# A change to a kernel

A Trainium2 kernel in Tile. Each change is traced through the code before it is run; then its result is given, and at the end why.

## The inputs

From the reference program:

~~~python
D_MODEL = 1024
BATCH = 1
SEQ = 1024
DEPTH = 1
DEC_BATCH = 1
DEC_SEQ = 32
PAST_LEN = 512
CHUNK = 64
N_META = 16
Q_BLOCK = 128
SB_HEADS = 8
SB_HEAD_DIM = 64
SB_WIDTH = SB_HEADS * SB_HEAD_DIM
HG_HEADS = 4
HG_HEAD_DIM = 128
HG_WIDTH = HG_HEADS * HG_HEAD_DIM
D_FF = 2816
EPS = 1e-6
IN_SPLITS = [SB_WIDTH, SB_WIDTH, SB_WIDTH, HG_WIDTH, HG_WIDTH, HG_WIDTH, HG_WIDTH, D_MODEL, D_MODEL]
N_IN = sum(IN_SPLITS)
kernel_name = 'streaming_stickbreak_hgrn2_macaron'
_drawn_inputs = setup_inputs
def setup_inputs(seed: int = 0) -> dict:
    key = jax.random.key(seed)
    ks = jax.random.split(key, 32)
    nrm = lambda k, s, sc: jax.random.normal(k, s, jnp.float32) * sc
    gain = lambda k, s: 1.0 + 0.02 * jax.random.normal(k, s, jnp.float32)
    L_cache = N_META + PAST_LEN
    return {
        'x_prompt': nrm(ks[0], (BATCH, SEQ, D_MODEL), 1.0),
        'x_sample': nrm(ks[1], (DEC_BATCH, DEC_SEQ, D_MODEL), 1.0),
        'cache_sb_k': nrm(ks[2], (DEPTH, DEC_BATCH, L_cache, SB_HEADS, SB_HEAD_DIM), 1.0),
        'cache_sb_v': nrm(ks[3], (DEPTH, DEC_BATCH, L_cache, SB_HEADS, SB_HEAD_DIM), 1.0),
        'state_hgrn': nrm(ks[4], (DEPTH, DEC_BATCH, HG_HEADS, HG_HEAD_DIM, HG_HEAD_DIM), 0.5),
        'meta_tokens': nrm(ks[5], (N_META, D_MODEL), 1.0),
        'ffn1_norm': gain(ks[6], (DEPTH, D_MODEL)),
        'ffn1_w_gate': nrm(ks[7], (DEPTH, D_MODEL, D_FF), D_MODEL ** -0.5),
        'ffn1_w_up': nrm(ks[8], (DEPTH, D_MODEL, D_FF), D_MODEL ** -0.5),
        'ffn1_w_down': nrm(ks[9], (DEPTH, D_FF, D_MODEL), D_FF ** -0.5),
        'mix_norm': gain(ks[10], (DEPTH, D_MODEL)),
        'w_in': nrm(ks[11], (DEPTH, D_MODEL, N_IN), D_MODEL ** -0.5),
        'b_gate': nrm(ks[12], (DEPTH, 2 * D_MODEL), 0.02),
        'hg_lb_logits': nrm(ks[13], (DEPTH + 1, HG_WIDTH), 0.1),
        'hg_out_norm': gain(ks[14], (DEPTH, HG_WIDTH)),
        'w_branch_a': nrm(ks[15], (DEPTH, SB_WIDTH, D_MODEL), SB_WIDTH ** -0.5),
        'w_branch_b': nrm(ks[16], (DEPTH, HG_WIDTH, D_MODEL), HG_WIDTH ** -0.5),
        'w_out': nrm(ks[17], (DEPTH, D_MODEL, D_MODEL), D_MODEL ** -0.5),
        'ffn2_norm': gain(ks[18], (DEPTH, D_MODEL)),
        'ffn2_w_gate': nrm(ks[19], (DEPTH, D_MODEL, D_FF), D_MODEL ** -0.5),
        'ffn2_w_up': nrm(ks[20], (DEPTH, D_MODEL, D_FF), D_MODEL ** -0.5),
        'ffn2_w_down': nrm(ks[21], (DEPTH, D_FF, D_MODEL), D_FF ** -0.5),
        'final_norm': gain(ks[22], (D_MODEL,)),
    }
def setup_inputs(seed=0):
    import zlib
    import numpy as np
    out = dict(_drawn_inputs(seed))
    spreads = {}
    factors = {'ffn1_norm': 5.47,
     'b_gate': 22.554,
     'hg_out_norm': 64.0,
     'ffn2_norm': 8.0,
     'final_norm': 7.965,
     'cache_sb_k': 8.0,
     'cache_sb_v': 6.738}
    for name, (base, spread) in spreads.items():
        noise = np.random.default_rng([zlib.crc32(name.encode()), seed]).standard_normal(out[name].shape)
        drawn = base * np.exp(spread * noise) if base else spread * noise
        out[name] = __import__('jax').numpy.asarray(drawn.astype(out[name].dtype))
    for name, factor in factors.items():
        out[name] = (out[name] * factor).astype(out[name].dtype)
    return out
~~~

## The kernel

This version passes the check below. Parts that the changes do not touch are left out, as marked.

~~~python
from contextlib import ExitStack
import numpy as np
import concourse.bass as bass
import concourse.tile as tile
from concourse import mybir
from concourse._compat import with_exitstack
F32 = mybir.dt.float32
F32R = mybir.dt.float32r
BF16 = mybir.dt.bfloat16
AF = mybir.ActivationFunctionType
ALU = mybir.AluOpType
AX = mybir.AxisListType
P = 128
D = 1024
KC = D // P
N_META = 16
SEQ = 1024
NS = 32
T = N_META + SEQ + NS
SAMP0 = N_META + SEQ
TT = ((0, 400), (400, 384), (784, 288))
TD = ((16, 384), (400, 384), (784, 288))
TW = 400
QW = T // 4
QW2 = (T - N_META) // 4
SLOTS = (3, 3, 2)
PLACES = ((0, 0, 0), (1, 0, 0), (1, 1, 0), (0, 1, 0), (0, 0, 1), (1, 0, 1), (1, 1, 1), (0, 1, 1))
NAMES = ("B11", "T3", "B21", "T2", "T4", "T1", "B22")
D_FF = 2816
FC = D_FF // P
# ... lines 31 to 39 left out
GW = 384
LEVELS = (64, 32, 16, 8, 4, 2, 1)
NF = len(LEVELS) - 1
def _constants():
    ident = np.eye(P, dtype=np.float32)
    ones = np.ones((P, P), np.float32)
# ... lines 46 to 51 left out
        same = (s[:, None] // (2 * L)) == (s[None, :] // (2 * L))
# ... lines 53 to 55 left out
    masks.append(np.eye(BL, dtype=np.float32))
    masks = np.tile(np.stack(masks, 1).reshape(BL, NF * BL), (4, 1))
    return np.ascontiguousarray(
        np.concatenate([ident, ones, causal, sample, masks], 1))
C_ID, C_ON, C_CA, C_SM, C_HG, C_END = 0, 128, 256, 384, 416, 416 + NF * BL
BANKS = {"mm": 2, "z": 4, "tr": 1, "o": 1}
def rev(ap):
    last = ap.ap[-1]
    return bass.AP(ap.tensor, ap.offset + (last[1] - 1) * last[0],
                   [list(x) for x in ap.ap[:-1]] + [[-last[0], last[1]]])
@with_exitstack
def tile_encoder_step(ctx, tc, x_prompt, x_sample, cache_k, cache_v, state_hgrn, meta_tokens,
                      ffn1_norm, ffn1_w_gate, ffn1_w_up, ffn1_w_down, mix_norm, w_in, b_gate,
                      hg_lb_logits, hg_out_norm, w_branch_a, w_branch_b, w_out,
                      ffn2_norm, ffn2_w_gate, ffn2_w_up, ffn2_w_down, final_norm, const,
                      y_prompt, y_sample, o_pk, o_pv, o_phg, o_sk, o_sv, o_shg):
    nc = tc.nc
    V, A, G = nc.vector, nc.scalar, nc.gpsimd
    class InOrder:
        on, last = False, None
        def queue(self, made):
            if self.on:
                if self.last is not None:
                    tc.add_manual_dep(made.ins, self.last.name, order, reason="order")
                self.last = made.ins
            return made
        def matmul(self, *args, **more):
            return self.queue(nc.tensor.matmul(*args, **more))
        def transpose(self, *args, **more):
            return self.queue(nc.tensor.transpose(*args, **more))
    PE = InOrder()
    table = {"set": None, "used": []}
    order = mybir.DependencyInfo(mybir.DependencyClass.NoSync, mybir.DependencyReason.DATA)
    def functions(name):
        load = A.preload_act_table_set(name).ins
# ... lines 91 to 93 left out
    def act(out, in_, func, **more):
        i = A.activation(out, in_, func, **more).ins
        tc.add_manual_dep(i, table["set"].name, order, reason="table")
        table["used"].append(i)
    base = ctx.enter_context(tc.tile_pool(name="base", bufs=1))
    wp = ctx.enter_context(tc.tile_pool(name="wp", bufs=3))
    banks = {}
    def psum(kind):
        if "pool" in banks:
            banks.pop("pool").__exit__(None, None, None)
# ... lines 104 to 106 left out
    dram = ctx.enter_context(tc.tile_pool(name="dram", bufs=1, space=bass.MemoryType.DRAM))
    psum("singles")
    rot = [0]
    def bank(tag=None, rotate=False):
        if rotate:
            tag = ("mm", "z", "mm", "z", "tr", "z", "o", "z")[rot[0] % 8]
            rot[0] += 1
        return banks["of"].tile([P, 512], F32, tag=tag, name=f"ps_{tag}", bufs=BANKS[tag])
    def two_banks(tag):
        return banks["of"].tile([P, 2, 512], F32, tag=tag, name=tag, bufs=2 if tag == "pu" else 1)
# ... lines 117 to 123 left out
    ones = cst[:, C_ON:C_ON + P]
    gains = base.tile([P, 3, KC], F32, name="gains")
    nc.gpsimd.dma_start(gains[:, 0, :], ffn1_norm[0].rearrange("(k p) -> p k", p=P))
# ... lines 127 to 133 left out
    class Wide:
        def __init__(self, tag, dt):
            self.tiles = [base.tile([P, KC, max(n, SLOTS[j] * QW // 2)], dt, tag=f"{tag}{j}", name=f"{tag}{j}")
                          for j, (_, n) in enumerate(TT)]
        def __getitem__(self, key):
            p, k, s = key
            for tile_, (t0, n) in zip(self.tiles, TT):
# ... lines 141 to 144 left out
    def weights(parts, own=None):
        raw = wp.tile([P, D], F32, tag="raw", name="raw", bufs=2)
        n = 0
        for src, k in parts:
            m = src.shape[-1]
            dst = raw[:, n:n + k * m]
            if k > 1:
                nc.sync.dma_start(dst.rearrange("p (k m) -> p k m", k=k),
                                  src.rearrange("(k p) m -> p k m", p=P))
            else:
                nc.sync.dma_start(dst, src)
            n += k * m
        if own is None:
            hi = wp.tile([P, D], F32R, tag="whi", name="whi")
            lo = wp.tile([P, D], F32R, tag="wlo", name="wlo")
        else:
            hi, lo = own()
        A.activation(hi, raw, AF.Copy)
        V.tensor_tensor(lo, raw, hi.bitcast(F32), op=ALU.subtract)
        return hi, lo
    mark = [None]
    def products(ps, n, terms):
        last = len(terms) - 1
        for j, (wh, wl, xh, xl) in enumerate(terms):
            PE.matmul(ps[:, :n], wh, xh, start=(j == 0), stop=False)
            PE.matmul(ps[:, :n], wh, xl, start=False, stop=False)
            mark[0] = PE.matmul(ps[:, :n], wl, xh, start=False, stop=(j == last)).ins
    def ktile(w, k):
        return w[:, k * P:(k + 1) * P]
    def split(dst_h, dst_l, src):
        A.activation(dst_h, src, AF.Copy)
        V.tensor_tensor(dst_l, src, dst_h.bitcast(F32), op=ALU.subtract)
    width = [TW]
    homes = {"junk": ("ms", 1), "diag": ("ys", 1)}
    def temp(pool, tag, bufs=2):
        tag, bufs = homes.get(tag, (tag, bufs))
        return pool.tile([P, width[0]], F32, tag=tag, name=f"t_{tag}", bufs=bufs)
    def normalise(pool, srcs, xh, xl, j, R, t0, n):
        s = slice(t0, t0 + n)
        for k in range(KC):
            g = gains[:, j, k:k + 1]
            A.activation(xh[:, k, s], srcs[k], AF.Copy, scale=g)
            V.scalar_tensor_tensor(xl[:, k, s], srcs[k], g, xh[:, k, s].bitcast(F32),
                                   op0=ALU.mult, op1=ALU.subtract)
        tots = []
        for first, last, eng in ((0, 5, G), (5, KC, V)):
            tot = temp(pool, "ys" if tots else "ms", 1)
            A.activation(tot[:, :n], srcs[first], AF.Square)
            for k in range(first + 1, last):
                sq = temp(pool, "sq")
                A.activation(sq[:, :n], srcs[k], AF.Square)
                eng.tensor_tensor(tot[:, :n], tot[:, :n], sq[:, :n], op=ALU.add)
            tots.append(tot)
        def finish():
            ps = bank(rotate=True)
            PE.matmul(ps[:, :n], ones, tots[0][:, :n], start=True, stop=False)
            PE.matmul(ps[:, :n], ones, tots[1][:, :n], start=False, stop=True)
# ... lines 202 to 210 stand in the diff
        y = pool.tile([P, width[0]], F32, tag="ys", name="ys", bufs=1)[:, :n]
        A.activation(ms, ps[:, :n], AF.Identity, scale=1.0 / D, bias=epsb)
        act(y, ms, AF.Ln)
        act(y, y, AF.Exp, scale=-0.5)
        eng.tensor_tensor(ms, ms, y, op=ALU.mult)
        eng.tensor_tensor(ms, ms, y, op=ALU.mult)
        eng.tensor_scalar(ms, ms, -0.5, 1.5, op0=ALU.mult, op1=ALU.add)
        eng.tensor_tensor(R[:, s], y, ms, op=ALU.mult)
    def chunks(acc, t0, n):
        return [acc[:, k, t0:t0 + n] for k in range(KC)]
    def silu(out, in_):
        if table["name"] != "silu_and_others":
            functions("silu_and_others")
        act(out, in_, AF.Silu)
    x1_dram = dram.tile([P, KC, T], F32, name="x1_dram")
    gate_dram = dram.tile([16, P, T], F32, name="gate_dram")
    x0_dram = dram.tile([P, KC, T], F32, name="x0_dram")
    x2_dram = dram.tile([P, KC, T], F32, name="x2_dram")
    mid_dram = [dram.tile([FC // 2, P, 2, 7, 2, qw], F32, name=f"mid{j}_dram") for j, qw in enumerate((QW, QW2))]
    bg = base.tile([P, 16], F32, name="bg")
    hgn = base.tile([P, HG], F32, name="hgn")
    lg = base.tile([P, 2, HG], F32, name="lg")
    def constants():
        nc.sync.dma_start(cst2, const[:, C_CA:])
        for j, g in ((1, mix_norm), (2, ffn2_norm)):
            nc.sync.dma_start(gains[:, j, :], g[0].rearrange("(k p) -> p k", p=P))
        nc.sync.dma_start(bg, b_gate[0].rearrange("(k p) -> p k", p=P))
# ... lines 238 to 240 left out
    def slots(tag, j, dt, n=None, qw=QW):
        n = SLOTS[j] if n is None else n
        return base.tile([P, n, 4, qw], dt, tag=f"{tag}{j}", name=f"{tag}{j}s")
    def product(ps, w, x, first):
        wh, wl = w
        xh, xl = x
        n = xh.shape[-1]
        for k in range(4):
            for j, (a, b) in enumerate(((wh, xh), (wh, xl), (wl, xh))):
                mark[0] = PE.matmul(ps[:, :n], ktile(a, k), b[:, k, :], start=(first and k == 0 and j == 0),
                                    stop=(k == 3 and j == 2), skip_group_check=True).ins
    class Seven:
        def __init__(self, pool, t0, qw, w_gate, w_up, mids, tags, homes):
            self.pool, self.t0, self.qw, self.w_gate, self.w_up, self.tags = pool, t0, qw, w_gate, w_up, tags
            self.mids, self.homes = mids, homes
            self.B, self.X, self.ahead = {}, {}, {}
            self.gs, self.later, self.groups = [], [], 0
            self.stages = ["R", "st", "s", "s", "R", "st", "s"]
        def tile(self, name, shape, dt=F32):
            tag, bufs = self.tags[name]
            return self.pool.tile(shape, dt, tag=tag, name=name, bufs=bufs)
        def where(self, g, th, b):
            c = self.t0 + (2 * b + th) * self.qw
            return g[:, c:c + self.qw]
        def send(self, i, gs):
            def part(c, th):
                return gs[c][:, self.t0:].rearrange("p (b t n) -> p b t n", b=2, t=2)[:, :, th]
            def away(name, v, left=None, right=None):
                def work():
                    if left is not None:
                        V.tensor_tensor(v, left, right, op=ALU.subtract)
                    at = self.stages.pop(0) if i == FC // 2 - 1 else ("R", "st")[len(self.later) % 2]
                    shape = [P, 2, 2, self.qw]
                    if at == "R":
                        st = base.tile(shape, F32R, tag="R", name="st")
                    elif at == "st":
                        st = self.pool.tile(shape, F32R, tag="st", name="st", bufs=1)
                    else:
                        st = self.tile(at, shape, F32R)
                    split(st[:, :, 0], st[:, :, 1], v)
                    nc.gpsimd.dma_start(self.mids[i, :, :, NAMES.index(name)], st.bitcast(F32))
                self.later.append(work)
            b11, b12, b21, b22 = (part(c, th) for c in range(2) for th in range(2))
            away("B11", b11)
            away("T1", b11, b12, b11)
            away("B21", b21)
            away("T3", b12, b22, b12)
            away("B22", b22)
            away("T2", b22, b22, b11)
            away("T4", b21, b21, b22)
        def tick(self):
            self.groups += 1
            if self.later and self.groups % 2:
# ... lines 294 to 303 stand in the diff
                b, th = divmod(q, 2)
                pss = []
                for wh, wl in (gw, uw):
                    ps = bank(rotate=True)
                    for kh in range(2):
# ... lines 309 to 314 stand in the diff
            self.gs.append(g)
            if len(self.gs) == 2:
                self.send(0, self.gs)
        def spare(self):
            return [self.tile("raw2", [P, D], F32R) for _ in range(2)]
        def hilo(self, raw, n):
            h = wp.tile([P, D], F32R, tag="whi", name="whi")
            l = wp.tile([P, D], F32R, tag="wlo", name="wlo")
            split(h[:, :n], l[:, :n], raw)
            return [(h[:, x:x + 512], l[:, x:x + 512]) for x in range(0, n, 512)]
        def unit(self, w, i, gs, gate):
            qw, where, hilo, X = self.qw, self.where, self.hilo, self.X
            raws = []
            for x in range(2):
                raw = self.tile("raw2", [P, D]) if x else wp.tile([P, D], F32, tag="raw", name="raw", bufs=2)
                c = 2 * i + x
                nc.sync.dma_start(raw.rearrange("p (k m) -> p k m", k=KC),
                                  w[0][:, c * P:(c + 1) * P].rearrange("(k p) m -> p k m", p=P))
                raws.append(raw)
            a11, a12, a21, a22 = (r[:, x:x + 512] for r in raws for x in (0, 512))
            A11, A12 = hilo(raws[0], D)
            sa = self.tile("S", [P, D])
            s2, s1 = sa[:, :512], sa[:, 512:]
            V.tensor_tensor(s1, a21, a22, op=ALU.add)
# ... lines 339 to 345 left out
            def out(c, th, b, part, ps):
                to = where(gs[c], th, b)
                if gate:
                    if part is not None:
                        V.tensor_tensor(to, part, ps[:, :qw], op=ALU.add)
                    silu(to, ps[:, :qw] if part is None else to)
                else:
                    if part is not None:
                        V.tensor_tensor(part, part, ps[:, :qw], op=ALU.add)
                    V.tensor_tensor(to, ps[:, :qw] if part is None else part, to, op=ALU.mult)
            parts = [self.tile("s", [P, 4, qw]) for b in range(2)]
            x, y, z = {}, {}, {}
            def first(b):
                x[b] = bank(rotate=True)
                product(x[b], A11, X["B11", b], True)
                A.activation(parts[b][:, 0], x[b][:, :qw], AF.Copy)
            def second(b):
                z[b] = bank(rotate=True)
# ... lines 364 to 368 left out
            def fourth(b):
                y[b] = bank(rotate=True)
# ... lines 371 to 381 left out
            steps = first, second, third, fourth, fifth, sixth, seventh
# ... lines 383 to 391 left out
        def rest(self):
            for i in range(1, FC // 2):
                gs = [self.tile("g", [P, T]) for _ in range(2)]
                self.unit(self.w_gate, i, gs, True)
                self.unit(self.w_up, i, gs, False)
                while self.later:
                    self.later.pop(0)()
                self.send(i, gs)
        class Home:
            def __init__(self, ff, i):
                self.ff, self.i, self.at = ff, i, {}
            def load(self, b):
                ff, j = self.ff, self.i % 3
                tag, n = ((("xh0", 6), ("xh1", 6)), (("xl0", 6), ("xl1", 6)), (("xh2", 4), ("xl2", 4)))[j][b]
                t = base.tile([P, n, 2, ff.qw], F32R, tag=tag, name=f"u_{tag}")
                nc.sync.dma_start(t.bitcast(F32), ff.mids[self.i, :, b, 0:n])
                for x in range(n):
                    self.at[NAMES[x], b] = t[:, x]
            def load_rest(self):
                ff, j = self.ff, self.i % 3
                x = 6 if j < 2 else 4
                for tag, bufs in ff.homes[j]:
                    t = ff.pool.tile([P, 2, 2, ff.qw], F32R, tag=tag, name=f"u_{tag}", bufs=bufs)
                    nc.sync.dma_start(t.bitcast(F32), ff.mids[self.i, :, :, x])
# ... lines 416 to 424 left out
        def lanes(self, w, which, own=None):
            raw = wp.tile([P, D], F32, tag="raw", name="raw", bufs=2)
# ... lines 427 to 432 left out
            else:
                for l, (k, m) in enumerate(which):
# ... lines 435 to 438 left out
            ah, al = [self.tile(own[0] if own else "g", [P, 3, 2, P], F32R) for _ in range(2)]
            split(ah[:, 0], al[:, 0], a11)
            split(ah[:, 1], al[:, 1], a12)
            split(ah[:, 2], al[:, 2], a22)
            s = self.tile("S", [P, 4, 2, P])
            V.tensor_tensor(s[:, 2], a21, a22, op=ALU.add)
# ... lines 445 to 447 left out
            if own and own[1]:
                sh, sl = [self.tile(own[1], [P, 4, 2, P], F32R) for _ in range(2)]
            else:
                sh = wp.tile([P, 4, 2, P], F32R, tag="whi", name="whi")
                sl = wp.tile([P, 4, 2, P], F32R, tag="wlo", name="wlo")
            split(sh, sl, s)
            out = {name: (ah[:, x], al[:, x]) for x, name in enumerate(("A11", "A12", "A22"))}
            out.update({name: (sh[:, x], sl[:, x]) for x, name in enumerate(("S3", "S2", "S1", "S4"))})
            return out
        def down(self, w, resid, final, after, early):
            qw, last = self.qw, FC // 2 - 1
            accs = [slots("acc", j, F32, None, qw) for j in range(3)]
            self.acc = acc = [accs[m // 3][:, m % 3] for m in range(KC)]
            begun = set()
            class Job:
                def __init__(job, units, mp, b=None):
                    job.units, job.mp, job.b, job.done = units, mp, b, None
                def tile(job, tag):
                    return two_banks(tag) if job.b is None else bank("o" if tag == "pf" else "z")
                def at(job, ps):
                    return ps[:, :, :qw] if job.b is None else ps[:, :qw]
                def product(job, ps, a, x, first):
                    for b in range(2) if job.b is None else (job.b,):
                        to = ps[:, b, :qw] if job.b is None else ps[:, :qw]
                        for u, (unit, W, lane) in enumerate(job.units):
                            (wh, wl), v = W[a], unit.at[x, b]
                            for j, (p, q) in enumerate(((wh, 0), (wh, 1), (wl, 0))):
                                mark[0] = PE.matmul(to, p[:, lane], v[:, q], start=(first and u == 0 and j == 0),
                                                    stop=(u == len(job.units) - 1 and j == 2),
                                                    skip_group_check=True).ins
# ... lines 478 to 512 left out
            def run(jobs):
# ... lines 514 to 519 left out
                before = None
                for job in jobs:
# ... lines 522 to 534 left out
                    before = job
# ... lines 536 to 557 left out
            ahead = self.lanes(w, ((0, 0), (1, 0)), ("raw2", None))
# ... lines 559 to 592 left out
    with tc.tile_pool(name="f1", bufs=2) as pool:
        ff = Seven(pool, 0, QW, ffn1_w_gate, ffn1_w_up, mid_dram[0],
                   dict(g=("g", 4), s=("s", 2), S=("S", 2), raw2=("raw2", 2)),
                   ((("xe2", 1),), (("xe3", 1),), (("xe0", 1), ("xe1", 1), ("st", 1))))
        B, X = ff.B, ff.X
        def f32s(tag, bufs=2):
# ... lines 599 to 622 left out
        R = base.tile([P, T], F32, tag="R", name="R")
        functions("silu_and_others")
        def scales(tiles):
# ... lines 626 to 628 left out
            for j, xt in enumerate(tiles):
                for h in range(2):
                    junk = temp(pool, "junk")
                    A.activation(junk.bitcast(BF16)[:, :512], xt[:, h * 512:(h + 1) * 512], AF.Square,
                                 accum_out=ss[:, h, j:j + 1])
            ms, y, r1 = ss[:, 0, :m], ss[:, 1, :m], ss[:, 2, :m]
# ... lines 635 to 653 left out
        hi, lo = ([slots(tag, j, F32R) for j in range(3)] for tag in ("xh", "xl"))
        def kept(x):
            return hi[x // 3][:, x % 3], lo[x // 3][:, x % 3]
        B.update({key: kept(x) for x, key in enumerate(PLACES)})
        plain = [slots("acc", j, F32, 3) for j in range(2)]
        last = [extra(j, F32) for j in range(2)]
        def value(kh, th, b):
            return last[b] if (kh, th) == (1, 0) else plain[b][:, {(0, 0): 0, (0, 1): 1, (1, 1): 2}[kh, th]]
        def columns(q):
            b, th = divmod(q, 2)
# ... lines 664 to 678 left out
        def sums(b):
# ... lines 680 to 682 left out
            if b == 0:
                free = slots("acc", 2, F32R)
# ... lines 685 to 692 left out
            free = slots("acc", b, F32R)
# ... lines 694 to 723 left out
        homes.update(sq=("S", 2))
        def early1():
            fed["w"] = weights([(w_in[0][:, COL_ZF:COL_ZF + P], KC)])
        def after1(b):
            if "R" not in fed:
                fed.update(xh=big("xh", F32R), xl=big("xl", F32R), R=base.tile([P, T], F32, tag="R", name="R"))
# ... lines 730 to 736 left out
        waiting.pop(0)()
# ... lines 738 to 740 left out
        xh, xl, R = xh1, xl1, R1
        def project(col, evac, tiles=TT):
            project_all([(col, evac)], tiles)
        def project_all(units, tiles=TT, rotate=False, between=None, ahead=()):
            ws = list(ahead) + [weights([(w_in[0][:, col:col + P], KC)]) for col, _ in units[len(ahead):]]
# ... lines 746 to 761 left out
        def zf_unit(h):
            def evac(ps, t0, n):
# ... lines 764 to 766 left out
                if not waiting:
# ... lines 768 to 773 left out
        PE.on = True
        project_all([zf_unit(h) for h in range(3)], TT, True, lambda: waiting and waiting.pop(0)(),
                    [fed["w"]])
        PE.on, PE.last = False, None
# ... lines 778 to 789 left out
    with tc.tile_pool(name="hg", bufs=1) as pool:
# ... lines 791 to 848 left out
        def decays(f, kg, q, r0, wr, wf):
# ... lines 850 to 859 left out
            ms = [m]
# ... lines 861 to 898 left out
            last = None
# ... lines 900 to 903 left out
            if wr > wf:
# ... lines 905 to 910 left out
                last = by_block[32][:, wf // 32:wf // 32 + 1]
# ... lines 912 to 915 left out
        for h in range(HG):
            qs, ivs, ims = heads.pop(h)
            S = None
            for g, (t0, n) in enumerate(TT):
# ... lines 920 to 931 left out
                ms, qe, kd, total = decays(f, kg, q, r0, wr, wf)
# ... lines 933 to 1013 left out
                sq = pool.tile([P, GW], F32, tag="gst", name="sq", bufs=2)
# ... lines 1015 to 1034 left out
    with tc.tile_pool(name="at", bufs=1) as pool:
# ... lines 1036 to 1042 left out
        def fine(p):
            out = []
            for name in "qk":
                out.append([pool.tile([P, SEQ], F32R, tag=name + x, name=name + x) for x in "hl"])
# ... lines 1047 to 1051 left out
        def weigh(parts, n, carry):
# ... lines 1053 to 1063 left out
            one = oneb[:rows, 0:1].to_broadcast([rows, n])
# ... lines 1065 to 1068 left out
        def flip(at, rows, cols, tag="tr"):
# ... lines 1070 to 1082 left out
        class Whole:
            def __init__(self, p, i, k0, k1, carry, group):
                self.p, self.i, self.k0, self.k1, self.carry, self.group = p, i, k0, k1, carry, group
                self.n = k1 - k0
                self.diag = k1 == P * (i + 1)
                self.cols = [(c, P) for c in range(0, self.n, P)]
# ... lines 1089 to 1124 left out
        class Ends:
            rows = slice(0, 2 * NS)
            def __init__(self, p, k0, k1, carry, group):
                self.p, self.k0, self.k1, self.carry, self.group = p, k0, k1, carry, group
                self.n = k1 - k0
                self.cols = [(c, min(P, self.n)) for c in range(0, self.n, P)]
# ... lines 1131 to 1158 left out
        class Cached:
            n = 256
            def __init__(self, p, both):
                self.p, self.both = p, both
            def scores(self):
                p = self.p
                kc = pool.tile([P, 5, P], F32, tag="raw", name="kc", bufs=3)
# ... lines 1166 to 1188 left out
            def flips(self):
# ... lines 1190 to 1206 left out
                if p % 2 == 1:
                    a1, carry = weigh([(slice(0, P), zs[:, 512:560])], 48, None)
                    a0, _ = weigh([(slice(0, P), zs[:, 0:512])], 512, carry)
# ... lines 1210 to 1213 left out
        class Sample:
            n = 256
            def __init__(self, p, both):
                self.p, self.both = p, both
            def scores(self):
                pass
            def flips(self):
                a1, a0 = self.both["at"]
                self.T = (flip(a1, P, [(0, N_META), (N_META, NS)]),
                          flip(a0, P, [(c, P) for c in range(0, 512, P)], "z"))
            def values(self):
                po = bank("o")
                T1, T0 = self.T
                for x in range(2):
                    pp_, vc_, vs_ = self.p + x, self.both["vc"][x], self.both["vs"][x]
                    oc = x * NS
                    for e in range(2):
                        rs = slice(e * HD, (e + 1) * HD)
# ... lines 1232 to 1234 left out
                        PE.matmul(out, vc_[:N_META, 4, rs], T1[:N_META, r0:r0 + 32], start=False, stop=False)
# ... lines 1236 to 1239 left out
        def projected(p, name):
            f = pool.tile([P, T], F32, tag="raw", name="raw", bufs=3)
# ... lines 1242 to 1245 left out
            def done():
                kept = samp.setdefault(p, {})
                if name != "v":
                    raws.setdefault(p, {})[name], kept[name] = f, keep(f, p, name)
# ... lines 1250 to 1253 left out
                kept["v"] = vs
                return rows_out(p, f, o_pv, o_sv, vt, vs)
            return col + p * P, evac, TT, done
        def gate(j):
            return gate_spec(pool, j) + (TD, lambda: [])
        def rows_out(p, src, dp, ds, vt, vs):
            hs = slice(2 * p, 2 * p + 2)
            kt = [None]
            def block(g):
                ps = bank("mm")
                for j in range(4):
                    c = g * 512 + j * P
                    PE.transpose(ps[:, j * P:(j + 1) * P], src[:, c:c + P], ident)
                if vt is not None:
                    dst = vt[:, 4 * g:4 * g + 4, :]
                else:
                    dst = pool.tile([P, 4, P], F32, tag="kt", name="kt", bufs=1)
                A.activation(dst, ps.rearrange("p (j c) -> p j c", c=P), AF.Copy)
                r0 = g * 512
                for e in range(2):
                    nc.sync.dma_start(
                        dp[0, 0, r0:r0 + 512, 2 * p + e, :].rearrange("(j r) c -> r j c", r=P),
                        dst[:, :, e * HD:(e + 1) * HD])
            def ends_():
                ps = bank("mm")
                PE.transpose(ps[:N_META, :P], src[:, SEQ:SAMP0], ident)
                PE.transpose(ps[:NS, P:2 * P], src[:, SAMP0:SAMP0 + NS], ident)
                if vt is not None:
                    dm, dsm = vt[:N_META, 8, :], vs
                else:
                    dm = pool.tile([N_META, P], F32, tag="gst", name="km", bufs=2)
                    dsm = pool.tile([NS, P], F32, tag="gst", name="ks", bufs=2)
                V.tensor_copy(dm, ps[:N_META, :P])
# ... lines 1287 to 1289 left out
            return [lambda: block(0), lambda: block(1), ends_]
        def stream(makers):
            specs = {}
            def ready(j):
                if j < len(makers) and j not in specs:
                    spec = makers[j]()
                    specs[j] = spec, weights([(w_in[0][:, spec[0]:spec[0] + P], KC)])
            ready(0)
            for j in range(len(makers)):
                (_, evac, tiles, done), (wh, wl) = specs.pop(j)
                for x, (t0, n) in enumerate(tiles):
                    ps = bank("mm")
                    products(ps, n, [(ktile(wh, k), ktile(wl, k), xh[:, k, t0:t0 + n], xl[:, k, t0:t0 + n])
                                     for k in range(KC)])
# ... lines 1304 to 1306 left out
                    yield done() if x == len(tiles) - 1 else []
        def pair_units(p):
            return [lambda name=name: projected(p, name) for name in "vkq"]
        def run_chunk(source, late):
            for work in next(source):
                late.append(work)
        pieces = []
        for p in range(4):
            carry, group = [None], {}
            pieces += [Ends(p, k0, k1, carry, group) for k0, k1 in ((SEQ, SAMP0), (512, SEQ), (0, 512))]
            for i in range(8):
# ... lines 1318 to 1320 left out
                pieces += [Whole(p, i, k0, k1, carry, group) for k0, k1 in ([(0, n)] if i < 4 else [(512, n), (0, 512)])]
        both = [{"vc": [], "vs": []} for _ in range(2)]
        pieces += [Cached(p, both[p // 2]) for p in range(4)] + [Sample(2 * x, both[x]) for x in range(2)]
        late = []
        first = stream(pair_units(0))
        for _ in range(9):
            run_chunk(first, late)
        todo = [12, 12, 12, 3 * (len(units) - 4), 3]
        gates = [lambda j=j: gate(j) for j in units]
        fill = stream([u for p in range(1, 4) for u in pair_units(p) + [gates.pop(0)]] + gates)
        PE.on = True
        while late:
            late.pop(0)()
        stages = [[x for x in pieces if getattr(x, "p", 0) == p and isinstance(x, (Whole, Ends))] for p in range(4)]
        stages.append(pieces[-6:])
        share = {}
        for count, stage in zip(todo, stages):
# ... lines 1338 to 1343 left out
        AHEAD = 2
        for x in pieces[:AHEAD]:
            x.scores()
        for s in range(len(pieces) + 1):
            if s:
                pieces[s - 1].values()
            if s < len(pieces):
                pieces[s].flips()
                if s + AHEAD < len(pieces):
                    pieces[s + AHEAD].scores()
                if late:
                    late.pop(0)()
                for _ in range(share[id(pieces[s])]):
                    run_chunk(fill, late)
        PE.on = False
    oh, ol = big("xh", F32R), big("xl", F32R)
    for t0, n in TD:
        for k in range(KC):
            split(oh[:, k, t0:t0 + n], ol[:, k, t0:t0 + n], oab[:, k, t0:t0 + n])
    width[0] = GW
    with tc.tile_pool(name="f2", bufs=2) as pool:
# ... lines 1365 to 1432 stand in the diff
            def less(out, kh, th, other, oh=None):
                cuts = sorted({x for q in (2 * b, 2 * b + 1) for c, _, w in pieces(q) for x in (c, c + w)})
                def at(kh, th, c, w):
                    t = N_META + (2 * b + th) * QW2 + c
                    return acc[:, 4 * kh:4 * kh + 4, t:t + w]
                for c, e in zip(cuts, cuts[1:]):
                    o = other[:, :, c:e] if oh is None else at(other, oh, c, e - c)
                    V.tensor_tensor(out[:, :, c:e], at(kh, th, c, e - c), o, op=ALU.subtract)
            def extra():
                return pool.tile([P, 4, QW2], F32R, tag="mh", name="xe", bufs=4)
            t1, t2 = f32s("S"), f32s("S")
            less(t1, 0, 1, 0, 0)
            if b == 0:
                X["T1", b] = extra(), extra()
                split(*X["T1", b], t1)
            less(t2, 1, 1, t1)
            if b == 0:
                X["T2", b] = extra(), extra()
                split(*X["T2", b], t2)
            t4 = f32s("s")
            less(t4, 1, 0, t2)
            if b == 0:
                t3 = f32s("S")
                less(t3, 1, 1, 0, 1)
                free = slots("acc", 0, F32R, None, QW2)
                X["T3", b] = free[:, 0], free[:, 1]
                X["spare"] = free[:, 2]
            else:
                t3 = ff.tile("g", [P, 4, QW2])
                less(t3, 1, 1, 0, 1)
                free = slots("acc", 1, F32R, None, QW2)
                X["T1", b] = X["spare"], free[:, 0]
                X["T2", b] = free[:, 1], free[:, 2]
                free = slots("acc", 2, F32R, None, QW2)
                X["T3", b] = free[:, 0], free[:, 1]
                split(*X["T1", b], t1)
# ... lines 1469 to 1508 stand in the diff
        for b in range(2):
            X["T4", b] = B[0, 1, b]
            split(*X["T4", b], t4s[b])
            X["B11", b], X["B21", b], X["B22", b] = B[0, 0, b], B[1, 0, b], B[1, 1, b]
        ff.rest()
        found = []
        def after2(half):
            if not found:
                found.append(base.tile([P, D], F32, tag="R", name="gfin"))
                nc.sync.dma_start(found[0], final_norm[None, :].to_broadcast([P, D]))
            gfin, = found
            acc = [a.rearrange("p q n -> p (q n)") for a in ff.acc]
            def rows(j):
                c0, r = (j * P, P) if j < 8 else (SEQ, NS)
                yt = pool.tile([P, D], F32, tag="gb", name="yt")
                ss = pool.tile([P, 2], F32, tag="ss", name="ss")
                junk = temp(pool, "junk").bitcast(BF16)[:, :512]
                pss = []
                for hf in range(2):
                    ps = bank(rotate=True) if half else bank(("mm", "mm", "tr")[rot[0] % 3])
                    rot[0] += not half
                    for k in range(4):
                        PE.transpose(ps[:r, k * P:(k + 1) * P], acc[4 * hf + k][:, c0:c0 + r], ident)
                    A.activation(junk[:r], ps[:r], AF.Square, accum_out=ss[:r, hf:hf + 1])
                    pss.append(ps)
                rs = pool.tile([P, 1], F32, tag="rs", name="rs")
                V.tensor_tensor(rs[:r], ss[:r, 0:1], ss[:r, 1:2], op=ALU.add)
                act(rs[:r], rs[:r], AF.Sqrt, scale=1.0 / D, bias=epsb[:r])
                V.reciprocal(rs[:r], rs[:r])
                for hf in range(2):
                    cs = slice(hf * 512, (hf + 1) * 512)
                    V.scalar_tensor_tensor(yt[:r, cs], pss[hf][:r], rs[:r], gfin[:r, cs],
# ... lines 1541 to 1546 left out
        ff.down(ffn2_w_down, x2_dram, "sqrt_and_others", after2, None)
    psum(None)
_INS = ["x_prompt", "x_sample", "cache_sb_k", "cache_sb_v", "state_hgrn", "meta_tokens",
        "ffn1_norm", "ffn1_w_gate", "ffn1_w_up", "ffn1_w_down", "mix_norm", "w_in", "b_gate",
        "hg_lb_logits", "hg_out_norm", "w_branch_a", "w_branch_b", "w_out",
        "ffn2_norm", "ffn2_w_gate", "ffn2_w_up", "ffn2_w_down", "final_norm"]
_OUTS = [(1, SEQ, D), (1, NS, D), (1, 1, N_META + SEQ, SB_HEADS, HD), (1, 1, N_META + SEQ, SB_HEADS, HD),
         (1, 1, HG, P, P), (1, 1, NS, SB_HEADS, HD), (1, 1, NS, SB_HEADS, HD), (1, 1, HG, P, P)]
def kernel(**inputs):
# ... lines 1556 to 1559 left out
    for name in _INS + ["const"]:
        a = _constants() if name == "const" else np.ascontiguousarray(inputs[name])
        arrays[f"in_{name}_dram"] = a
        args.append(nc.dram_tensor(f"in_{name}_dram", a.shape, mybir.dt.from_np(a.dtype), kind="ExternalInput").ap())
    for i, shape in enumerate(_OUTS):
        args.append(nc.dram_tensor(f"out_{i}_dram", shape, F32, kind="ExternalOutput").ap())
# ... lines 1566 to 1569 left out
~~~

## The check

Each version is built for the chip and then run in the instruction-level simulator with its race detector on. The run must end, and the outputs must be finite and agree with the reference within bounds. A version can fail by a data race, a semaphore race, a deadlock, NaN or inf, wrong values, a read of memory that it has not written, or a refusal by the build. The simulator fills memory that was never written with NaN and refuses most reads of bytes that still belong to an earlier tile. Tile gives a tile its slot at its first write; tiles of one tag take their slots in the order in which the code first writes them, while other ready work may be reordered; a deadlock over slots is found when the kernel is built.

## Change 1, to the kernel above

~~~diff
--- before.py
+++ after.py
@@ -202,9 +202,6 @@
             scale_rows(pool, ps, R, t0, n)
         waiting.append(finish)
     waiting = []
-    def finish_one():
-        while waiting:
-            waiting.pop(0)()
     def scale_rows(pool, ps, R, t0, n, eng=G):
         s = slice(t0, t0 + n)
         ms = pool.tile([P, width[0]], F32, tag="ms", name="ms", bufs=1)[:, :n]
@@ -294,10 +291,9 @@
                 self.later.pop(0)()
         def block(self, w, c):
             return weights([(w[0][:, c * P:(c + 1) * P], KC)])
-        def plain(self, c, before=lambda q: None, after=lambda q: None):
+        def plain(self, c, before=lambda q: None, after=lambda q: None, amid=lambda q: None):
             qw, where = self.qw, self.where
-            gw = self.ahead.pop(c) if c in self.ahead else self.block(self.w_gate, c)
-            uw = self.block(self.w_up, c)
+            gw, uw = self.ahead.pop(c, None) or [self.block(w, c) for w in (self.w_gate, self.w_up)]
             g = self.tile("g", [P, T])
             for q in range(4):
                 before(q)
@@ -309,6 +305,8 @@
                         ks = slice(kh * 512, (kh + 1) * 512)
                         product(ps, (wh[:, ks], wl[:, ks]), self.B[kh, th, b], kh == 0)
                     pss.append(ps)
+                    if len(pss) == 1:
+                        amid(q)
                 after(q)
                 silu(where(g, th, b), pss[0][:, :qw])
                 V.tensor_tensor(where(g, th, b), pss[1][:, :qw], where(g, th, b), op=ALU.mult)
@@ -1365,68 +1363,66 @@
         acc = big("acc", F32)
         for t0, n in TD:
             nc.sync.dma_start(acc[:, :, t0:t0 + n], x1_dram[:, :, t0:t0 + n])
-        def merge(m):
-            wh, wl = weights([(w_branch_a[0][:, m * P:(m + 1) * P], 4), (w_branch_b[0][:, m * P:(m + 1) * P], 4)])
-            mh = pool.tile([P, T], F32R, tag="mh", name="mh", bufs=4)
-            ml = pool.tile([P, T], F32R, tag="ml", name="ml", bufs=4)
-            ga = pool.tile([P, T], F32, tag="ga", name="ga")
-            gb = pool.tile([P, T], F32, tag="gb", name="gb")
-            for j, g in ((m, ga), (8 + m, gb)):
-                nc.sync.dma_start(g[:, N_META:], gate_dram[j, :, N_META:])
-                act(g[:, N_META:], g[:, N_META:], AF.Sigmoid, bias=bg[:, j:j + 1])
-            for t0, n in TD:
+        class Merge:
+            def __init__(self, m):
+                self.w = weights([(w_branch_a[0][:, m * P:(m + 1) * P], 4),
+                                  (w_branch_b[0][:, m * P:(m + 1) * P], 4)])
+                self.mh = pool.tile([P, T], F32R, tag="mh", name="mh", bufs=4)
+                self.ml = pool.tile([P, T], F32R, tag="ml", name="ml", bufs=4)
+                self.g = [pool.tile([P, T], F32, tag=tag, name=tag) for tag in ("ga", "gb")]
+                for j, g in zip((m, 8 + m), self.g):
+                    nc.sync.dma_start(g[:, N_META:], gate_dram[j, :, N_META:])
+                    act(g[:, N_META:], g[:, N_META:], AF.Sigmoid, bias=bg[:, j:j + 1])
+            def tile(self, t0, n):
                 s = slice(t0, t0 + n)
-                for k0, g in ((0, ga), (4, gb)):
+                wh, wl = self.w
+                for k0, g in zip((0, 4), self.g):
                     ps = bank(rotate=True)
                     products(ps, n, [(ktile(wh, k), ktile(wl, k), oh[:, k, s], ol[:, k, s])
                                      for k in range(k0, k0 + 4)])
                     V.tensor_tensor(g[:, s], ps[:, :n], g[:, s], op=ALU.mult)
+                ga, gb = self.g
                 G.tensor_tensor(ga[:, s], ga[:, s], gb[:, s], op=ALU.add)
-                split(mh[:, s], ml[:, s], ga[:, s])
-            return mh, ml
+                split(self.mh[:, s], self.ml[:, s], ga[:, s])
         R2 = base.tile([P, T], F32, tag="R", name="R")
         ff = Seven(pool, N_META, QW2, ffn2_w_gate, ffn2_w_up, mid_dram[1],
                    dict(g=("ml", 4), s=("ga", 2), S=("gb", 2), raw2=("raw2", 2)),
                    ((("mh", 4),), (("mh", 4),), (("mh", 4), ("mh", 4), ("st", 1))))
         B, X = ff.B, ff.X
-        homes.update(tot=("ga", 2), sq=("gb", 2), junk=("ms", 1))
-        def squares(t0, n):
-            tots = []
-            for first, last, eng in ((0, 4, G), (4, KC, V)):
-                tot = temp(pool, "tot")
-                A.activation(tot[:, :n], acc[:, first, t0:t0 + n], AF.Square)
+        homes.update(junk=("ms", 1))
+        def squares(t0, n, free):
+            s = slice(t0, t0 + n)
+            tots = [f[:, s] for f in free[:2]]
+            sqs = [f[:, s] for f in free[2:]]
+            for first, last, eng, tot in ((0, 4, G, tots[0]), (4, KC, V, tots[1])):
+                A.activation(tot, acc[:, first, s], AF.Square)
                 for k in range(first + 1, last):
-                    sq = temp(pool, "sq")
-                    A.activation(sq[:, :n], acc[:, k, t0:t0 + n], AF.Square)
-                    eng.tensor_tensor(tot[:, :n], tot[:, :n], sq[:, :n], op=ALU.add)
-                tots.append(tot)
+                    sq = sqs[k % 2]
+                    A.activation(sq, acc[:, k, s], AF.Square)
+                    eng.tensor_tensor(tot, tot, sq, op=ALU.add)
             def finish():
                 ps = bank(rotate=True)
-                PE.matmul(ps[:, :n], ones, tots[0][:, :n], start=True, stop=False)
-                PE.matmul(ps[:, :n], ones, tots[1][:, :n], start=False, stop=True)
+                PE.matmul(ps[:, :n], ones, tots[0], start=True, stop=False)
+                PE.matmul(ps[:, :n], ones, tots[1], start=False, stop=True)
                 scale_rows(pool, ps, R2, t0, n, V)
-                operands(t0, n)
-            waiting.append(finish)
-        def kept():
-            hi, lo = ([slots(tag, j, F32R, None, QW2) for j in range(3)] for tag in ("xh", "xl"))
-            B.update({key: (hi[x // 3][:, x % 3], lo[x // 3][:, x % 3]) for x, key in enumerate(PLACES)})
+            return finish
+        def kept(j):
+            hi, lo = (slots(tag, j, F32R, None, QW2) for tag in ("xh", "xl"))
+            B.update({key: (hi[:, x % 3], lo[:, x % 3]) for x, key in enumerate(PLACES) if x // 3 == j})
         def pieces(q):
             a, e = N_META + q * QW2, N_META + (q + 1) * QW2
             return [(max(a, t0) - a, max(a, t0), min(e, t0 + n) - max(a, t0)) for t0, n in TD
                     if max(a, t0) < min(e, t0 + n)]
         def operands(t0, n):
-            for q in range(4):
-                for c, t, w in pieces(q):
-                    if not t0 <= t < t0 + n:
-                        continue
-                    b, th = divmod(q, 2)
-                    for kh in range(2):
-                        for k in range(4 * kh, 4 * kh + 4):
-                            v = acc[:, k, t:t + w]
-                            V.scalar_tensor_tensor(v, v, gains[:, 2, k:k + 1], R2[:, t:t + w],
-                                                   op0=ALU.mult, op1=ALU.mult)
-                        h, l = B[kh, th, b]
-                        split(h[:, :, c:c + w], l[:, :, c:c + w], acc[:, 4 * kh:4 * kh + 4, t:t + w])
+            def part(q, kh, c, t, w):
+                for k in range(4 * kh, 4 * kh + 4):
+                    v = acc[:, k, t:t + w]
+                    V.scalar_tensor_tensor(v, v, gains[:, 2, k:k + 1], R2[:, t:t + w],
+                                           op0=ALU.mult, op1=ALU.mult)
+                h, l = B[kh, q % 2, q // 2]
+                split(h[:, :, c:c + w], l[:, :, c:c + w], acc[:, 4 * kh:4 * kh + 4, t:t + w])
+            return [lambda x=(q, kh) + p: part(*x) for q in range(4) for p in pieces(q) if t0 <= p[1] < t0 + n
+                    for kh in range(2)]
         def sums(b):
             def f32s(tag):
                 return ff.tile(tag, [P, 4, QW2])
@@ -1469,40 +1465,62 @@
                 split(*X["T2", b], t2)
             split(*X["T3", b], t3)
             return t4
-        def out_block(cs, mids, last):
-            ws = [weights([(w_out[0][c * P:(c + 1) * P, :], 1)], ff.spare if x == 2 else None) for x, c in enumerate(cs)]
-            def one(m, t0, n):
-                s = slice(t0, t0 + n)
-                ps = bank(rotate=True)
-                products(ps, n, [(ktile(wh, m), ktile(wl, m), mh[:, s], ml[:, s])
-                                 for (wh, wl), (mh, ml) in zip(ws, mids)])
-                V.tensor_tensor(acc[:, m, s], ps[:, :n], acc[:, m, s], op=ALU.add)
-            if last:
-                ff.ahead[0] = ff.block(ffn2_w_gate, 0)
-                for t0, n in TD:
-                    for m in range(KC):
-                        one(m, t0, n)
-                        if m % 2:
-                            nc.sync.dma_start(x2_dram[:, m - 1:m + 1, t0:t0 + n], acc[:, m - 1:m + 1, t0:t0 + n])
-                        if m == 2:
-                            finish_one()
-                    squares(t0, n)
-            else:
-                for m in range(KC):
-                    for t0, n in TD:
-                        one(m, t0, n)
+        def one(ws, mids, ms, s):
+            pss = [bank(rotate=True) for _ in ms]
+            for x, ((wh, wl), u) in enumerate(zip(ws, mids)):
+                for m, ps in zip(ms, pss):
+                    for j, (w, v) in enumerate(((wh, u.mh), (wh, u.ml), (wl, u.mh))):
+                        mark[0] = PE.matmul(ps[:, :s.stop - s.start], ktile(w, m), v[:, s], start=(x == 0 and j == 0),
+                                            stop=(x == len(ws) - 1 and j == 2), skip_group_check=True).ins
+            for m, ps in zip(ms, pss):
+                V.tensor_tensor(acc[:, m, s], ps[:, :s.stop - s.start], acc[:, m, s], op=ALU.add)
+                yield m
+        def out_weights(c, own=None):
+            return weights([(w_out[0][c * P:(c + 1) * P, :], 1)], own)
+        def out_block(cs, mids):
+            ws = [out_weights(c) for c in cs]
+            for t0, n in TD:
+                for ms in (range(4), range(4, KC)):
+                    list(one(ws, mids, ms, slice(t0, t0 + n)))
         mids = {}
-        for m in range(KC):
-            mids[m] = merge(m)
+        for m in range(6):
+            mids[m] = Merge(m)
+            for t in TD:
+                mids[m].tile(*t)
             if m in (2, 4):
-                out_block((m - 2, m - 1), [mids.pop(m - 2), mids.pop(m - 1)], False)
-            if m == 6:
-                out_block((4,), [mids.pop(4)], False)
+                out_block((m - 2, m - 1), [mids.pop(m - 2), mids.pop(m - 1)])
+        out_block((4, 5), [mids.pop(4), mids.pop(5)])
+        u6, u7 = Merge(6), Merge(7)
         functions("natural_log_exp_and_others")
-        kept()
         PE.on = True
-        out_block((5, 6, 7), [mids.pop(m) for m in range(5, KC)], True)
-        ff.plain(0, after=lambda q: finish_one())
+        ws = [out_weights(6), out_weights(7, ff.spare)]
+        finish, todo = None, []
+        for j, (t0, n) in enumerate(TD):
+            u6.tile(t0, n)
+            if j:
+                finish()
+            u7.tile(t0, n)
+            kept(j)
+            if j:
+                todo += operands(*TD[j - 1])
+            if j == 2:
+                ff.ahead[0] = [ff.block(w, 0) for w in (ffn2_w_gate, ffn2_w_up)]
+            for ms in (range(4), range(4, KC)):
+                for m in one(ws, (u6, u7), ms, slice(t0, t0 + n)):
+                    if m % 2:
+                        nc.sync.dma_start(x2_dram[:, m - 1:m + 1, t0:t0 + n], acc[:, m - 1:m + 1, t0:t0 + n])
+                        if todo:
+                            todo.pop(0)()
+            finish = squares(t0, n, u6.g + u7.g)
+        def amid(q):
+            if q == 0:
+                finish()
+                todo.extend(operands(*TD[2]))
+        def after(q):
+            for _ in range(2):
+                if todo:
+                    todo.pop(0)()
+        ff.plain(0, amid=amid, after=after)
         PE.on, PE.last = False, None
         t4s = [sums(b) for b in range(2)]
         ff.plain(1)
~~~

### Trace

1. The hunks in order.
 - `finish_one` is removed.
 - `plain` gains `amid`. `ahead[c]` now holds a pair of weight blocks, under tags whi/wlo/raw.
 - `merge(m)` becomes class `Merge`, with tags mh, ml (4 slots) and ga, gb (2 slots).
 - `homes` drops tot and sq. `squares` writes into the four gate tiles it is handed and returns `finish`.
 - `kept(j)` makes the xh/xl slots of one j. `operands` returns closures.
 - `one` becomes a generator that holds four PSUM banks. `out_block` takes pairs.
 - The tail is a loop over `TD` with Merge 6 and 7, followed by `plain(0, amid, after)`.

2. `plain`: is `self.ahead.pop(c, None) or [...]` always a pair of (hi, lo)? The only printed writer is `ff.ahead[0] = [ff.block(w, 0) for w in (ffn2_w_gate, ffn2_w_up)]`, a gate/up list that unpacks to two tuples. For any other c the fallback builds the same pair. Some f1 lines are left out, and none printed sets `ahead` or calls `finish_one`. The f1 work is drained by `waiting.pop(0)()`.

3. whi/wlo have three slots each. The order of first writes is: Merge 5, out 4, out 5, u6.w, u7.w, out 6, gate block, up block. Weights for 7 go to `ff.spare`, two raw2 tiles against two slots, and raw2 has no earlier user in f2.
 - u6.w, u7.w and out 6 reuse the slots of Merge 5, out 4 and out 5. Their last matmuls precede in the code.
 - The gate and up blocks need the slots of u6.w and u7.w. Their last readers are `u6.tile` and `u7.tile` at j=2, and `if j == 2: ff.ahead[0] = ...` comes after both.
 - Does the in-order PE chain make a cycle here? The waited matmuls stand earlier in that chain, so no.

4. mh/ml: out_block at m=2 consumes 0 and 1, at m=4 consumes 2 and 3, then (4, 5) goes. At most three units are live against four slots. With u6 and u7 live, `g` of `plain(0)` takes another ml slot. ga/gb hold two each: u6 and u7 take those of units 4 and 5, whose last use is in their `tile` calls.

5. Does `squares` overwrite gate columns still needed? `free` is [ga6, gb6, ga7, gb7], so tots are ga6 and gb6 and sqs are ga7 and gb7, all cut to s.
 - At j=0, s is 16..400. `u6.tile(0)` and `u7.tile(0)` have already read those columns through `split(self.mh[:, s], ...)`.
 - At j=1 the tiles use 400..784, untouched by the j=0 squares.
 - Both tots are first written by `A.activation(tot, acc[:, first, s], AF.Square)`. Each sq is written before its add. G reads and writes only SBUF.
 - `finish` reads tots at j+1, before anything else writes those columns. The later `sums` tiles under ga/gb come after `plain(0)`, hence after the last finish.

6. The operand slots: `kept(j)` names new tiles under xh{j}, xl{j}, which still carry `oh`/`ol`. QW2 = (1072-16)/4 = 264, so q0 is 16..280, q1 280..544, q2 544..808, q3 808..1072. PLACES 0-2 lie in slot 0, 3-5 in slot 1, 6-7 in slot 2.
 - j=1 queues operands(TD[0]): q0 (264 wide) and q1 (280..400, 120 wide), two kh each, four closures. q1 with kh=0 is place 3, in slot 1. Does B have it, and is oh tile 1 finished? `kept(1)` and `u7.tile(400, 384)` both precede the pops, and oh tile 1 covers exactly 400..784.
 - j=2 queues TD[1]: q1 400..544 and q2 544..784, four closures, in slots 0 and 1.
 - TD[2]: q2 784..808 and q3 808..1072, four closures. Only q3 touches slot 2 (places 6 and 7), after `u7.tile` at j=2.

7. Are the closures all drained before B is read? Pops occur at m=1, 3, 5, 7, so four per j, equal to the four queued at j=1 and at j=2. In `plain(0)`, q=0 reads places written from TD[0] alone. `amid(0)` runs the last finish and queues four; `after(0)` pops both q2 parts and `after(1)` both q3 parts. q=1 reads q1, complete since j=2; q=2 and q=3 come after their parts. The lambda's tuple (q, kh)+(c, t, w) matches `part(q, kh, c, t, w)`.

8. acc: an operand closure overwrites acc in range j-1. Its x2 DMA, its squares and its adds were all issued at j-1, and Tile orders the write after those reads. `one` at j adds into range j only. At j=1 the popped parts touch 16..400, and at j=2 they touch 400..784. R2 for range j-1 is written by `finish()` before its operands are queued, and the DRAM copy gets all eight m in each range through the odd-m pairs.

9. PSUM: the rotation is mm, z, mm, z, tr, z, o, z with 2, 4, 1, 1 slots. Four consecutive banks use at most two mm, two z, one tr and one o. Every generator is run to its end, so all four are evacuated before the next call. In `plain`, the first ps, the finish bank and the second ps are three consecutive tags, which also fit.

10. Accumulation groups in `one` interleave over m. Could a start flag clear another group's bits? The Trainium skill's PSUM page says a first_mm matmul clears its own 2 KiB bank and the quadrants written. Each ps here is a whole [P, 512] fp32 bank, so groups do not meet. start is x=0, j=0 and stop is the last x, j=2; each ps gets one start. Width is at most 384.

11. Activation sets: both Merge constructors run their Sigmoids before `functions("natural_log_exp_and_others")`. Finish at j=1, j=2 and in `amid(0)` uses Ln/Exp, and the first `silu` in `plain(0)` comes after `amid(0)` and `after(0)`, so the set changes once, afterwards. Copy, Square and Identity go outside `act`; the Trainium skill's ScalarE page names copy as filler in every set. The line joining a load to earlier uses is left out.

12. Names: `todo` and `finish` are rebound in the outer function before `amid` or `after` runs. `temp` under sq or tot has no printed caller left in f2; junk keeps ms. `less` still finds `pieces`. No new tag or larger shape appears, so space does not grow.

13. Weighing: no fault met in the printed lines. The riskiest new access is the write of place 3, in slot 1, from TD[0] at j=1, over `oh` tile 1; it is closed by `u7.tile(t0, n)` and `kept(j)` standing before the pops. The remaining doubt is in unseen f1 lines that might use `ahead` or `finish_one`. The forecast is that this version passes.

Verdict before the run: it passes the check (chance of passing: 88 in 100).

### Result

The version passed the check. It also gave the right result on a Trainium2 chip.

## Why change 1 passed

A near version deadlocked:

~~~text
DeadlockException: Deadlock detected!
Tile whi_19003 (needed by I-19005, InstActivation from kernel.py::162) is waiting for a slot of tag 'whi' (without tag= or offset=, a tile's tag is its name) of pool 'wp' (bufs=3); all of that tag's slots are held by whi_18936, whi_18951, whi_18997.
Tile raw_19205 (needed by I-19206, InstDMACopy from kernel.py::155) is waiting for a slot of tag 'raw' (without tag= or offset=, a tile's tag is its name) of pool 'wp' (bufs=2); all of that tag's slots are held by raw_19001, raw_19199.
[cut]
~~~

From that version to this one:

~~~diff
--- before.py
+++ after.py
@@ -1480,7 +1480,7 @@
         def out_block(cs, mids):
             ws = [out_weights(c) for c in cs]
-            for m in range(KC):
-                for t0, n in TD:
-                    list(one(ws, mids, (m,), slice(t0, t0 + n)))
+            for t0, n in TD:
+                for ms in (range(4), range(4, KC)):
+                    list(one(ws, mids, ms, slice(t0, t0 + n)))
         mids = {}
         for m in range(6):
@@ -1490,14 +1490,13 @@
             if m in (2, 4):
                 out_block((m - 2, m - 1), [mids.pop(m - 2), mids.pop(m - 1)])
+        out_block((4, 5), [mids.pop(4), mids.pop(5)])
         u6, u7 = Merge(6), Merge(7)
         functions("natural_log_exp_and_others")
-        u6.tile(*TD[0])
-        out_block((4, 5), [mids.pop(4), mids.pop(5)])
         PE.on = True
         ws = [out_weights(6), out_weights(7, ff.spare)]
         finish, todo = None, []
         for j, (t0, n) in enumerate(TD):
+            u6.tile(t0, n)
             if j:
-                u6.tile(t0, n)
                 finish()
             u7.tile(t0, n)
~~~

The tightest place is the `whi` slots. `weights` takes one per call from `wp` (`bufs=3`), and `u6` and `u7` each keep theirs through all three `TD` tiles. Here `out_block((4, 5), ...)` stands before `u6, u7 = Merge(6), Merge(7)`. Blocks 4 and 5 are therefore consumed first. After that only `u6.w`, `u7.w` and output block 6 live together, which makes three; block 7 goes to `ff.spare`. The gate and up blocks come at `j == 2`, after the last `u6.tile` and `u7.tile`, and take those two slots.

The near version built `u6` and `u7` first and ran `out_block((4, 5), ...)` with both still needed. `ws = [out_weights(c) for c in cs]` then wanted two more slots, and one was free. The message shows `whi_19003`, needed by an activation, with all slots held by `whi_18936`, `whi_18951`, `whi_18997`. These are likely the block 5 weights waiting on `u6.w`, `u7.w` and block 4. Block 4 is freed only by its last matmuls, which need PSUM banks; each bank of `out_block` is evacuated only after block 5's matmuls into it, so the eight banks stay held, and the later tiles of `u6` and `u7` take their banks later still. The `raw` line is likely a consequence, since `raw_19001` would be the source of that stuck activation. The rule comes from the code's slot count and the message; the near version gave no program for a chip.

The trace in hindsight. Step 3 decided it: it gave the order out 4, out 5, `u6.w`, `u7.w`, out 6, gate, up, and placed the gate and up blocks after the last readers of the units' weights, all within three `whi` slots. Step 13 called the place 3 write the riskiest access; the near version's run points to the slots of step 3 instead. Steps 2, 11 and 12 rested on left-out lines about `ahead`, `finish_one`, table loads and `temp` callers; the pass settles that doubt for this version.

To carry over. When a change keeps weight tiles live across a loop or moves a block that takes more of the same tag, list the tiles of that tag still to be read at each first write and compare the count with `bufs`.
